# A change to a kernel

A Trainium2 kernel in Tile for eight cores. Each change is traced through the code before it is run; then its result is given, and at the end why.

## The inputs

From the reference program:

~~~python
D_MODEL = 2048
BATCH = 1
SEQ = 256
DEPTH = 1
D_CONV = 512
N_CONV_GROUPS = 4
D_ATT = 1024
N_HEADS = 8
HEAD_DIM = 128
D_CFM = 512
N_CFM_GROUPS = 4
D_MIX = D_CONV + D_ATT + D_CFM
D_IN = 3 * D_CONV + 3 * D_ATT + 2 * D_CFM
SHORT_CONV_W = 3
CFM_CONV_W = 31
MOBA_BLOCK = 256
MOBA_TOPK = 3
Q_CHUNK = 64
N_GROUPS = 4
EXPERTS_PER_GROUP = 8
N_EXPERTS = N_GROUPS * EXPERTS_PER_GROUP
TOPK_IN_GROUP = 2
D_EXPERT = 512
ROW_BLOCK = 128
EPS = 1e-6
NEG = -1e30
kernel_name = 'hymba_parallel_conv_moba_conformer_hmoe'
_drawn_inputs = setup_float32
def setup_float32(seed: int = 0) -> dict:
    key = jax.random.key(0)
    ks = jax.random.split(key, 20)
    L, D = DEPTH, D_MODEL
    def nrm(k, shape, scale):
        return jax.random.normal(k, shape, jnp.float32) * scale
    return {
        'x': nrm(ks[0], (BATCH, SEQ, D), 1.0),
        'norm1_g': 1.0 + nrm(ks[1], (L, D), 0.01),
        'w_in': nrm(ks[2], (L, D, D_IN), D ** -0.5),
        'conv_a_w': nrm(ks[3], (L, SHORT_CONV_W, D_CONV), SHORT_CONV_W ** -0.5),
        'conv_c_w': nrm(ks[4], (L, CFM_CONV_W, D_CFM), CFM_CONV_W ** -0.5),
        'conv_c_b': nrm(ks[5], (L, D_CFM), 0.01),
        'ln_c_g': 1.0 + nrm(ks[6], (L, D_CFM), 0.01),
        'ln_c_b': nrm(ks[7], (L, D_CFM), 0.01),
        'w_out': nrm(ks[8], (L, D_MIX, D), D_MIX ** -0.5),
        'norm2_g': 1.0 + nrm(ks[9], (L, D), 0.01),
        'router_g_w': nrm(ks[10], (L, D, N_GROUPS), D ** -0.5),
        'router_g_b': nrm(ks[11], (L, N_GROUPS), 0.01),
        'router_e_w': nrm(ks[12], (L, D, N_EXPERTS), D ** -0.5),
        'router_e_b': nrm(ks[13], (L, N_EXPERTS), 0.01),
        'w_gate': nrm(ks[14], (L, N_EXPERTS, D, D_EXPERT), D ** -0.5),
        'w_up': nrm(ks[15], (L, N_EXPERTS, D, D_EXPERT), D ** -0.5),
        'w_down': nrm(ks[16], (L, N_EXPERTS, D_EXPERT, D), D_EXPERT ** -0.5),
        'final_g': 1.0 + nrm(ks[17], (D,), 0.01),
    }
def setup_float32(seed=0):
    import zlib
    import numpy as np
    out = dict(_drawn_inputs(seed))
    spreads = {}
    factors = {'norm1_g': 2.909,
     'conv_c_b': 3.441,
     'ln_c_g': 14.004,
     'ln_c_b': 49.054,
     'norm2_g': 3.218,
     'router_g_b': 8.883,
     'router_e_b': 19.693,
     'final_g': 180.779}
    for name, (base, spread) in spreads.items():
        noise = np.random.default_rng([zlib.crc32(name.encode()), seed]).standard_normal(out[name].shape)
        drawn = base * np.exp(spread * noise) if base else spread * noise
        out[name] = __import__('jax').numpy.asarray(drawn.astype(out[name].dtype))
    for name, factor in factors.items():
        out[name] = (out[name] * factor).astype(out[name].dtype)
    return out
def setup_inputs():
    return {k: jnp.asarray(v).astype(jnp.bfloat16) for k, v in setup_float32(0).items()}
~~~

## The kernel

This version passes the check below. Parts that the changes do not touch are left out, as marked.

~~~python
import numpy as np
import concourse.bass as bass
from concourse import mybir
from concourse.libnrt import PhysicalAddress, get_dma_mask_from_physical, logical_to_physical_core_id
BF = mybir.dt.bfloat16
F16 = mybir.dt.float16
F32 = mybir.dt.float32
ALU = mybir.AluOpType
ACTF = mybir.ActivationFunctionType
AX = mybir.AxisListType
AXES = ("core_a", "core_b", "hbm")
EPS = 1e-6
C = 64
C0 = 64
NE = 4
NB = 3
def input_shard_spec():
    return {
        "conv_a_w": (None, None, AXES),
        "conv_c_w": (None, None, AXES),
        "conv_c_b": (None, AXES),
        "ln_c_g": (None, AXES),
        "ln_c_b": (None, AXES),
        "w_out": (None, None, AXES),
        "router_g_w": (None, AXES, None),
        "router_e_w": (None, AXES, None),
        "w_gate": (None, AXES, None, None),
        "w_up": (None, AXES, None, None),
        "w_down": (None, AXES, None, None),
    }
def _core_of_rank(arm, rank):
    phys = logical_to_physical_core_id(arm.logical - arm.logical % 8 + rank, arm.node_id_4)
    return PhysicalAddress.from_phys(phys), get_dma_mask_from_physical(arm.pa.phys, phys)
def _consts(nc):
    p = np.arange(128)
    grp = (p[:, None] // 4 == p[None, :] // 4).astype(np.float32) / 2048
    slope = np.zeros((8, 128, 2), np.float32)
    for r in range(8):
        slope[r, :, 0] = 2.0 ** (-(r + 1))
        slope[r, :, 1] = 32 * r
    return (
        nc.inline_tensor(grp.astype(np.float32), name="ktab_f"),
        nc.inline_tensor(slope.reshape(1024, 2), name="ktab_slope"),
    )
def kernel(tc, ins, outs):
    nc = tc.nc
    out = outs[0][0]
    tab_f, tab_slope = _consts(nc)
    sy, act, dve, pool_e, pe = nc.sync, nc.scalar, nc.vector, nc.gpsimd, nc.tensor
    stream = []
    def load(out_ap, in_ap, units=10):
        i = sy.dma_start(out=out_ap, in_=in_ap)
        size = 1
        for d in out_ap.shape:
            size *= d
        total = size = -(-size // 65536)
        for prev, psize in reversed(stream):
            total += psize
            if total > units:
                tc.add_manual_dep(
                    i.ins,
                    prev.ins.name,
                    mybir.DependencyInfo(mybir.DependencyClass.Sync, mybir.DependencyReason.DATA),
                    reason="stream depth",
                )
                break
        stream.append((i, size))
    with (
        tc.sbuf_pool(name="const", bufs=1) as cst,
        tc.sbuf_pool(name="wts", bufs=1) as wp,
    ):
        st_lg = cst.tile([128, 2, 37], F32, name="lg")
        xn_all = cst.tile([128, 2, 8, 256], BF, name="xn_all")
        identb = cst.tile([128, 128], BF, name="identb")
        tri = cst.tile([128, 128], BF, name="tri")
        sel = cst.tile([128, 16], BF, name="sel")
        iota_all = cst.tile([128, C], BF, name="iota_all")
        iota = cst.tile([128, C], BF, name="iota")
        identf = cst.tile([128, 128], F32, name="identf")
        grpf = cst.tile([128, 128], F32, name="grpf")
        own = cst.tile([128, 2, 32], BF, name="own")
        slope = cst.tile([128, 2], F32, name="slope")
        gT2 = cst.tile([128, 16], F32, name="gT2")
        rbias = cst.tile([128, 36], BF, name="rbias")
        gf = cst.tile([128, 512], BF, name="gf")
        onesb = cst.tile([128, 128], BF, name="onesb")
        onesf = cst.tile([128, 128], F32, name="onesf")
        x_sb = wp.tile([128, 2, 2048], BF, name="x_sb", tag="Xg0")
        xv = ins["x"][0].rearrange("(c p) d -> p c d", p=128)
        w12 = wp.tile([128, 16, 256], BF, name="w12", tag="Xg3")
        win = ins["w_in"][0].rearrange("(k p) c -> p k c", p=128)
        def load_x(q):
            load(x_sb[:, :, 512 * q : 512 * q + 512], xv[:, :, 512 * q : 512 * q + 512])
        def load_w12(q):
            load(w12[:, 4 * q : 4 * q + 4], win[:, 4 * q : 4 * q + 4, bass.ds(sec_sp, 256)])
        load_x(0)
        load_x(1)
        load_x(2)
        pid_sp = sy.partition_id()
        par_sp, duo_sp = pid_sp % 2, pid_sp // 2
        sec_sp = par_sp * 512 + duo_sp % 2 * 4096 + pid_sp // 4 * 256 + 512
        load_w12(0)
        load_x(3)
        load_w12(1)
        load_w12(2)
        load_w12(3)
        pid_dve = dve.partition_id()
        par_dve = pid_dve % 2
        par_pe = pe.partition_id() % 2
        pid_pool = pool_e.partition_id()
        epst = cst.tile([128, 1], F32, name="epst")
        act.preload_act_table_set("natural_log_exp_and_others")
        pool_e.memset(onesb[:], 1.0)
        pool_e.affine_select(out=identb[:], in_=onesb[:], pattern=[[-1, 128]], compare_op=ALU.is_equal, fill=0.0, base=0, channel_multiplier=1)
        pool_e.memset(epst[:], EPS)
        def rsqrt(dst, src, scale, part=slice(0, 128)):
            act.activation(dst, src, ACTF.Ln, bias=epst[part], scale=scale)
            act.activation(dst, dst, ACTF.Exp, scale=-0.5)
        pool_e.memset(onesf[:], 1.0)
        pool_e.tensor_copy(identf[:], identb[:])
        def load_expert(e, slot, depth=10, nk=2):
            gs = ins["w_gate"][0, e].rearrange("(p k) f -> p k f", p=128)
            us = ins["w_up"][0, e].rearrange("(p k) f -> p k f", p=128)
            ds_ = ins["w_down"][0, e].rearrange("(k p) f -> p k f", p=128)
            gt, dt_ = [], []
            for q in range(4):
                g = wp.tile([128, 2, 4, 512], BF, name="wgu", tag=f"{slot}g{q}")
                gt.append(g)
                for s in range(0, 4, nk):
                    k0 = 4 * q + s
                    load(g[:, 0, s : s + nk, :], gs[:, k0 : k0 + nk], depth)
                    load(g[:, 1, s : s + nk, :], us[:, k0 : k0 + nk], depth)
            for q in range(4):
                d = wp.tile([128, 4, 512], BF, name="wd", tag=f"{slot}d{q}")
                dt_.append(d)
                for s in range(0, 4, nk):
                    if e == 3 and q == 3:
                        load(d[:, :, 128 * s : 128 * s + 256], ds_[:, :, 512 * q + 128 * s : 512 * q + 128 * s + 256])
                    else:
                        load(d[:, s : s + nk], ds_[:, s : s + nk, 512 * q : 512 * q + 512], depth)
            return gt, dt_
        with tc.sbuf_pool(name="pa", bufs=1) as pa, tc.psum_pool(name="psd", bufs=1) as pd, tc.psum_pool(name="psa", bufs=7) as psp:
            def bank():
                return psp.tile([128, 512], F32, name="bk", tag="bk")
            def bankb():
                return psp.tile([128, 1024], BF, name="bkb", tag="bk")
            ln_src = pa.tile([1, 512], F32, name="ln_src")
            ln_dst = pa.tile([8, 512], F32, name="ln_dst")
            ac_src = pa.tile([128, 2, 256], BF, name="ac_src")
            ac_dst = pa.tile([128, 8, 2, 256], BF, name="ac_dst")
            yb_src = pa.tile([128, 256], F16, name="yb_src")
            yb_dst = pa.tile([128, 8, 256], F16, name="yb_dst")
            st_src = pa.tile([128, 2, 37], F32, name="st_src")
            st_dst = pa.tile([128, 8, 2, 37], F32, name="st_dst")
            xn_src = pa.tile([128, 2, 256], BF, name="xn_src")
            kvq = pa.tile([128, 3, 256], F32, name="kvq")
            t12 = pa.tile([128, 2, 256], F32, name="t12")
            cc_ctx = tc.collective(
                replica_groups=[list(range(8))],
                shared_outs=[ln_dst[:], ac_dst[:], yb_dst[:], st_dst[:], xn_all[:], kvq[:], t12[:]],
                sems=8,
            )
            cc = cc_ctx.__enter__()
            s_ln, s_ya, s_yb, s_st, s_xn, s_yc, s_pr, s_qd = cc.sems
            gv = pa.tile([16, 128], BF, name="gv")
            act.dma_start(out=gv[:], in_=ins["norm1_g"][0].rearrange("(k p) -> k p", p=128))
            wq = wp.tile([128, 8, 256], BF, name="wq", tag="Xd0")
            wx = [wp.tile([128, 8, 256], BF, name="wx_", tag=f"Xd{1 + h}") for h in range(2)]
            wb = wp.tile([128, 16, 64], BF, name="wb", tag="Xd3")
            for dst, off, wid in (
                (wb[:], 0, 64),
                (None, 2560, 256),
                (wq, 1536, 256),
            ):
                if off == 2560:
                    sy.dma_start(out=slope[:], in_=tab_slope[bass.ds(pid_sp * 128, 128), :])
                for h in range(2):
                    if off == 2560:
                        for g in range(0, 8, 4):
                            load(wx[h][:, g : g + 4], win[:, 8 * h + g : 8 * h + g + 4, bass.ds(par_sp * 1024 + duo_sp * 256 + off, 256)])
                    elif off == 1536:
                        for g in range(4 * h, 4 * h + 4, 2):
                            load(wq[:, g : g + 2], win[:, bass.ds(par_sp * 8 + g, 2), bass.ds(duo_sp * 256 + off, 256)])
                    else:
                        load(dst[:, 8 * h : 8 * h + 8], win[:, 8 * h : 8 * h + 8, bass.ds(pid_sp * wid + off, wid)])
            cw = pa.tile([31, 128], BF, name="cw")
            dve.memset(cw[:], 0.0)
            pool_e.dma_start(out=cw[28:31, 0:64], in_=ins["conv_a_w"][0])
            pool_e.dma_start(out=cw[:, 64:128], in_=ins["conv_c_w"][0])
            cvec = pa.tile([128, 3], BF, name="cvec")
            dve.memset(cvec[:], 0.0)
            for i, n in enumerate(("conv_c_b", "ln_c_g", "ln_c_b")):
                pool_e.dma_start(out=cvec[64:128, i : i + 1], in_=ins[n][0].rearrange("(p o) -> p o", o=1))
            rwa = pa.tile([128, 2, 4], BF, name="rwa")
            rwb = pa.tile([128, 2, 32], BF, name="rwb")
            pool_e.dma_start(out=rwa[:], in_=ins["router_g_w"][0].rearrange("(p m) e -> p m e", p=128))
            pool_e.dma_start(out=rwb[:], in_=ins["router_e_w"][0].rearrange("(p m) e -> p m e", p=128))
            rrow = pa.tile([1, 36], BF, name="rrow")
            pool_e.dma_start(out=rrow[:, 0:4], in_=ins["router_g_b"][0:1, :])
            pool_e.dma_start(out=rrow[:, 4:36], in_=ins["router_e_b"][0:1, :])
            g2l = pa.tile([128, 18], BF, name="g2l")
            pool_e.dma_start(
                out=g2l[:, 0:2],
                in_=ins["norm2_g"][0, bass.ds(pid_pool * 256, 256)].rearrange("(p m) -> p m", p=128),
            )
            pool_e.dma_start(out=g2l[:, 2:18], in_=ins["norm2_g"][0].rearrange("(p k) -> p k", p=128))
            gT = pa.tile([128, 16], F32, name="gT")
            cwT = pa.tile([128, 31], F32, name="cwT")
            cvf = pa.tile([128, 5], F32, name="cvf")
            R = pa.tile([128, 256], F32, name="R")
            hi = wp.tile([128, 16, 256], BF, name="hi", tag="Xg1")
            lo = wp.tile([128, 16, 256], BF, name="lo", tag="Xg2")
            scr = wp.tile([128, 2048], BF, name="scr", tag="Bd3")
            scr2 = wp.tile([128, 2048], BF, name="scr2", tag="Bd2")
            bias = pa.tile([128, 2, 256], F32, name="bias")
            g2f = pa.tile([128, 2], F32, name="g2f")
            rwg = pa.tile([128, 2, 36], F32, name="rwg")
            xl = pa.tile([128, 2, 256], BF, name="xl")
            xl_flat = xl[:].rearrange("p a b -> p (a b)")
            wac = pa.tile([128, 8, 256], BF, name="wac")
            wyb = pa.tile([128, 8, 256], BF, name="wyb")
            wo = ins["w_out"][0]
            for h in range(2):
                load(wac[0:64, 4 * h : 4 * h + 4], wo[256 * h : 256 * h + 256].rearrange("(r p) c -> p r c", p=64), 7)
                load(wac[64:128, 4 * h : 4 * h + 4], wo[1536 + 256 * h : 1792 + 256 * h].rearrange("(r p) c -> p r c", p=64), 7)
            for h in range(4):
                load(wyb[:, 2 * h : 2 * h + 2], wo[512 + 256 * h : 768 + 256 * h].rearrange("(r p) c -> p r c", p=128), 7)
            eA = load_expert(0, "A", 7, 1)
            def fpa(name, w=256):
                return pa.tile([128, w], F32, name=name)
            ms = tc.manual_schedule(engines={mybir.EngineType.PE, mybir.EngineType.Activation, mybir.EngineType.DVE, mybir.EngineType.Pool})
            ms.__enter__()
            cbuf = wp.tile([128, 4, 256], F32, name="cbuf", tag="Bd1")
            zbuf = wp.tile([128, 1024], F32, name="zbuf", tag="Bd0")
            zp, dr = zbuf[:, 0:286], zbuf[:, 512:768]
            pT = pa.tile([128, 2, 256], F32, name="pT")
            pool_e.memset(zp[:, 0:30], 0.0)
            pool_e.memset(pT[:, 1, 0:128], 0.0)
            pool_e.tensor_copy(cvf[:, 0:3], cvec[:])
            pool_e.tensor_scalar(cvf[:, 3:5], cvec[:, 1:3], -1.0, None, ALU.mult)
            pool_e.tensor_copy(g2f[:], g2l[:, 0:2])
            pool_e.tensor_copy(gT2[:], g2l[:, 2:18])
            for m in range(2):
                pool_e.tensor_scalar(rwg[:, m, 0:4], rwa[:, m], g2f[:, m : m + 1], None, ALU.mult)
                pool_e.tensor_scalar(rwg[:, m, 4:36], rwb[:, m], g2f[:, m : m + 1], None, ALU.mult)
            dps = pd.tile([128, 512], F32, name="dps")
            def warm(n):
                for _ in range(n):
                    pe.matmul(dps[:, 0:128], onesb[:], onesb[:], start=True, stop=True)
            def warm512(n):
                for _ in range(n):
                    pe.matmul(dps[:], onesb[:], xl_flat, start=True, stop=True)
            warm(20)
            gps = bankb()
            pe.transpose(gps[:, 0:16], gv[:], identb[0:16, 0:16])
            dve.tensor_copy(gT[:], gps[:, 0:16])
            dve.tensor_reduce(sel[:], identb[:].rearrange("p (b a) -> p a b", a=16), AX.X, ALU.max)
            p1 = bank()
            def xpose(k):
                xt = bankb()
                for c in range(2):
                    pe.transpose(xt[:, c * 128 : c * 128 + 128], x_sb[:, c, 128 * k : 128 * k + 128], identb[:])
                act.activation(hi[:, k], xt[:, 0:256], ACTF.Copy, scale=gT[:, k : k + 1])
                dve.scalar_tensor_tensor(lo[:, k], xt[:, 0:256], gT[:, k : k + 1], hi[:, k], ALU.mult, ALU.subtract)
            def pstep(ps, w, k, mcols=128):
                pe.matmul(ps[0:mcols, 0:256], w[:, k], hi[:, k], start=(k == 0), stop=False)
                pe.matmul(ps[0:mcols, 0:256], w[:, k], lo[:, k], start=False, stop=(k == 15))
            p2 = bank()
            ss = pa.tile([128, 2, 4], F32, name="ss")
            rstd = pa.tile([128, 2], F32, name="rstd")
            rstdq = pa.tile([128, 2], F32, name="rstdq")
            def square(q):
                cols = slice(512 * q, 512 * q + 512)
                act.activation(scr[:, cols], x_sb[:, 0, cols], ACTF.Square, accum_out=ss[:, 0, q : q + 1])
                dve.scalar_tensor_tensor(scr2[:, cols], x_sb[:, 1, cols], 1.0, x_sb[:, 1, cols], ALU.mult, ALU.mult, accum_out=ss[:, 1, q : q + 1])
            LAG = 5
            for k in range(16 + LAG):
                if k < 16:
                    xpose(k)
                if k in (7, 10, 13, 15):
                    square((7, 10, 13, 15).index(k))
                if k >= LAG:
                    pstep(p1, w12[:, :, 0:128], k - LAG)
                    pstep(p2, w12[:, :, 128:256], k - LAG)
            dve.tensor_reduce(rstd[:], ss[:], AX.X, ALU.add)
            rsqrt(rstd[:], rstd[:], 1.0 / 2048)
            for c in range(2):
                dve.tensor_scalar(dr[:, 128 * c : 128 * c + 128], identf[:], rstd[:, c : c + 1], None, ALU.mult)
            half = cbuf[:, 2:4]
            act.copy(half[:, 0], p1[:, 0:256])
            dve.tensor_copy(half[:, 1], p2[:, 0:256])
            act.preload_act_table_set("sigmoid_and_others")
            dve.tensor_scalar(rstdq[:], rstd[:], 128.0**-0.5, None, ALU.mult)
            dve.tensor_copy(xl[:], x_sb[:, :, bass.ds(pid_dve * 256, 256)])
            for arm in tc.SwitchCoreId([mybir.EngineType.Pool], n=128):
                rank = arm.logical % 8
                i, base = rank % 4, rank - rank % 4
                mine = t12[64 * (i // 2) : 64 * (i // 2) + 64, i % 2]
                for j in range(4):
                    part = half[64 * (j % 2) : 64 * (j % 2) + 64, j // 2]
                    if j != i:
                        dst, mask = _core_of_rank(arm, base + j)
                        cc.remote_dma(mine, part, remote_sem=s_qd, pid=dst.pnc, routing_id=dst.rid, dma_engine_mask=mask)
                pool_e.tensor_copy(mine, half[64 * (i % 2) : 64 * (i % 2) + 64, i // 2])
            cc.wait_inc(s_qd, 48, acquire=[t12[:]])
            rps = bank()
# ... lines 307 to 325 left out
            qbuf = wp.tile([128, 4, 256], F32, name="qbuf", tag="Bd3")
            pair_src, qT, vT = qbuf[:, 0:2], qbuf[:, 2], qbuf[:, 3]
            px = {}
            pq = {}
            def q_part(who, col, ks):
                for k in ks:
                    for i, t in enumerate((hi, lo)):
                        pe.matmul(pq[who][:, 0:256], wq[:, k, bass.ds(col, 128)], t[:, bass.ds(par_pe * 8 + k, 1)], start=(k + i == 0), stop=(k + i == 8))
# ... lines 334 to 342 left out
            v = pa.tile([128, 2, 128], F32, name="v")
            sc = [bank(), bank()]
            def value(c):
                pv = bank()
                pe.transpose(pv[:, 0:128], vT[:, 128 * c : 128 * c + 128], identf[:])
                return pv
# ... lines 349 to 351 left out
            sm = pa.tile([128, 2, 256], F32, name="sm")
            mx = pa.tile([128, 2, 3], F32, name="mx")
            ND = 20
# ... lines 355 to 389 left out
            xnT = pa.tile([128, 2, 256], F32, name="xnT")
# ... lines 391 to 406 left out
            def bstep(k):
                pe.matmul(p3[0:64, 0:256], wb[:, k], hi[:, k], start=(k == 0), stop=(k == 15))
                pe.matmul(p3[64:128, 0:256], wb[:, k], lo[:, k], start=(k == 0), stop=(k == 15))
# ... lines 410 to 466 left out
            for m in range(2):
                for r in range(8):
                    pe.matmul(xps[m][:, 0:256], wyb[:, r, bass.DynSlice(m, 128, step=2)], yb_dst[:, r], start=False, stop=False, skip_group_check=True)
            warm512(12)
            for m in range(2):
                for r in range(8):
                    for hl in range(2):
                        pe.matmul(xps[m][:, 0:256], wac[:, r, bass.DynSlice(m, 128, step=2)], ac_dst[:, r, hl], start=False, stop=(r == 7 and hl == 1), skip_group_check=True)
                if m == 0:
                    act.copy(xnT[:, m], xps[m][:, 0:256])
# ... lines 477 to 497 left out
        with (
            tc.sbuf_pool(name="pb", bufs=1) as pb,
            tc.psum_pool(name="psf", bufs=1) as psf,
            tc.psum_pool(name="psg", bufs=1) as psg,
            tc.psum_pool(name="psb", bufs=5) as psp,
        ):
            def bank():
                return psp.tile([128, 512], F32, name="bk", tag="bk")
            def bankb():
                return psp.tile([128, 1024], BF, name="bkb", tag="bk")
            eX = load_expert(2, "X")
            eC = load_expert(3, "A")
            load(grpf[:], tab_f[:])
            load(gf[:], ins["final_g"].rearrange("(o j f) -> o j f", o=1, j=4).to_broadcast([32, 4, 512]))
            experts = [eA, eB, eX, eC]
            order = {mybir.EngineType.PE, mybir.EngineType.Activation, mybir.EngineType.DVE}
# ... lines 514 to 516 left out
            rstd2 = cst.tile([128, 2], F32, name="rstd2")
# ... lines 518 to 520 left out
            gm = cst.tile([128, 2, 1], F32, name="gm")
            dve.tensor_reduce(gm[:], lg[:, :, 0:4], AX.X, ALU.max)
            eg = cst.tile([128, 2, 4], F32, name="eg")
            dve.tensor_tensor(eg[:], lg[:, :, 0:4], gm[:].to_broadcast([128, 2, 4]), ALU.subtract)
            pen = cst.tile([128, 2, 4], F32, name="pen")
            dve.tensor_scalar(pen[:], eg[:], 0.0, -1e30, ALU.is_lt, ALU.mult)
            act.activation(eg[:], eg[:], ACTF.Exp)
            le = cst.tile([128, 2, 32], F32, name="le")
            mx8 = cst.tile([128, 2, 8], F32, name="mx8")
# ... lines 530 to 537 left out
            lel = cst.tile([128, 2, NE], F32, name="lel")
            dve.tensor_copy(lel[:], le[:, :, bass.ds(pid_dve * NE, NE)])
            m1 = cst.tile([128, 2, NE], F32, name="m1")
            m2 = cst.tile([128, 2, NE], F32, name="m2")
            A = cst.tile([128, 2, NE], F32, name="A")
            Ab = cst.tile([128, 2, NE], BF, name="Ab")
            G = cst.tile([128, 2, NE], F32, name="G")
# ... lines 545 to 554 left out
            pos = cst.tile([128, 2, NE], F32, name="pos")
# ... lines 556 to 558 left out
            P = pb.tile([128, 2, NE, C], BF, name="P")
            GPd = pb.tile([128, 2, 3, 2, C], BF, name="GPd")
# ... lines 561 to 566 left out
            def gates():
                pg = cst.tile([128, 2, 1], F32, name="pg")
                dve.tensor_reduce(pg[:], eg[:], AX.X, ALU.add)
                e2 = cst.tile([128, 2, 1], F32, name="e2")
                dve.tensor_tensor(e2[:], mx8[:, :, 1:2], mx8[:, :, 0:1], ALU.subtract)
                act.activation(e2[:], e2[:], ACTF.Exp)
                gg = cst.tile([128, 2, 2], F32, name="gg")
# ... lines 574 to 579 left out
                cmax = cst.tile([128, 1], F32, name="cmax")
                cint = cst.tile([128, 1], mybir.dt.int32, name="cint")
                pos_x = cst.tile([128, 2, NB, NE], F32, name="pos_x")
                g_x = cst.tile([128, 2, NB, NE], F32, name="g_x")
# ... lines 584 to 589 left out
            h2T = pb.tile([128, 16, NE, C], BF, name="h2T")
            xnf = xn_all[:].rearrange("p c r f -> p c (r f)")
            fin = psf.tile([128, 512], F32, name="fin")
            fin2 = psf.tile([128, 512], F32, name="fin2")
# ... lines 594 to 598 left out
                        xnf[:, c, 512 * j : 512 * j + 512],
                        start=(c == 0),
                        stop=True,
                        tile_position=(0, 32 * j),
                        skip_group_check=True,
                    )
            xown = pb.tile([128, 512], BF, name="xown")
            for k in range(16):
                if k == 6:
                    gates()
                hp_ = bank()
                for c in range(2):
                    pe.matmul(hp_[:, 0 : NE * C], xnf[:, c, bass.DynSlice(k, 128, step=16)], P[:, c].rearrange("p e s -> p (e s)"), start=(c == 0), stop=(c == 1))
                dst = h2T[:, k].rearrange("p e s -> p (e s)")
                if k % 2 == 0 or k == 9:
                    act.activation(dst, hp_[:, 0 : NE * C], ACTF.Copy, scale=gT2[:, k : k + 1])
                else:
                    dve.tensor_scalar(dst, hp_[:, 0 : NE * C], gT2[:, k : k + 1], None, ALU.mult)
            act.copy(xown[:], fin[:])
            G, cint, pos_x, g_x = gate_tiles
            for c in range(2):
                for e in range(2):
                    pool_e.tensor_scalar(GPd[:, c, 0, e], iota[:], pos[:, c, e : e + 1], G[:, c, e : e + 1], ALU.is_equal, ALU.mult)
                for e in range(2, NE):
                    pool_e.tensor_scalar(GPd[:, c, e - 1], iota[:, None, :].to_broadcast([128, 2, C]), pos[:, c, e : e + 1], G[:, c, e : e + 1], ALU.is_equal, ALU.mult)
            gpt = pb.tile([128, 3, 256], BF, name="gpt")
            ms.__exit__(None, None, None)
            ms = tc.manual_schedule(engines=order)
            ms.__enter__()
            def by_owner(ap, order):
                return ap.rearrange(f"p {order} -> p c s a", c=2, s=8, a=16)
            y01 = pb.tile([128, 4, 512], BF, name="y01")
            y_sb = pb.tile([128, 2, 4, 256], BF, name="y_sb")
            def gate(gu, tag="hT0"):
                sg = pb.tile([128, 256], F32, name="sg")
                sl = act.activation(sg[:], gu[:, 0:256], ACTF.Silu)
                hb = pb.tile([128, 256], BF, name="hb", tag="b" + tag)
                dve.tensor_tensor(hb[:], sg[:], gu[:, 256:512], ALU.mult)
                return hb, sl, tag
            def turn(hb_):
                hb, sl, tag = hb_
                ht = bankb()
                for fi in range(2):
                    pe.transpose(ht[:, 128 * fi : 128 * fi + 128], hb[:, 128 * fi : 128 * fi + 128], identb[:])
                hT = pb.tile([128, 2, 2, C], BF, name="hT", tag=tag)
                dve.tensor_copy(hT[:].rearrange("p a b s -> p (a b s)"), ht[:, 0:256])
                return hT, sl
            def activate(gu, tag="hT0"):
                return turn(gate(gu, tag))
            def gu_step(gu, lhs, rhs, k):
                for h in range(2):
                    pe.matmul(gu[64 * h : 64 * h + 64, :], lhs, rhs[:, :, 256 * h : 256 * h + 256], start=(k == 0), stop=(k == 15))
            def gate_up_mm(e, gu=None, ks=range(16)):
                wgt, _ = experts[e]
                gu = gu or bank()
                for k in ks:
                    gu_step(gu, h2T[:, k, e], wgt[k // 4][:, :, k % 4], k)
                return gu
            def down(w, hT, dst, i):
                yp = bank()
                for f in range(4):
                    h, fi = f // 2, f % 2
                    for dh in range(2):
                        pe.matmul(yp[64 * dh : 64 * dh + 64, 0:256], hT[:, fi, h], w[:, f, 256 * dh : 256 * dh + 256], start=(f == 0), stop=(f == 3))
                if i % 2:
                    act.copy(dst, yp[:, 0:256])
                else:
                    dve.tensor_copy(dst, yp[:, 0:256])
            hb0 = gate(gate_up_mm(0, psg.tile([128, 512], F32, name="gu0", tag="g")))
            gu1 = gate_up_mm(1, ks=range(0, 8))
            gps2 = bankb()
            for e in range(3):
                for c in range(2):
                    pe.transpose(gps2[:, e * 256 + c * 128 : e * 256 + c * 128 + 128], GPd[:, c, e].rearrange("p u s -> p (u s)"), identb[:])
            for e in range(3):
                act.copy(by_owner(gpt[:, e], "(c s a)"), by_owner(gps2[:, 256 * e : 256 * e + 256], "(s c a)"))
            gate_up_mm(1, gu1, range(8, 16))
            hTs = [turn(hb0)[0]]
            hb1 = gate(gu1, "hT1")
            gu2 = gate_up_mm(2, ks=range(0, 8))
            hTs.append(turn(hb1)[0])
            for q in range(4):
                yp = bank()
                for f in range(4):
                    h, fi = f // 2, f % 2
                    for e in range(2):
                        pe.matmul(yp[64 * e : 64 * e + 64, :], hTs[e][:, fi, h], experts[e][1][q][:, f], start=(f == 0), stop=(f == 3))
                if q % 2:
                    act.copy(y01[:, q], yp[:])
                else:
                    dve.tensor_copy(y01[:, q], yp[:])
            gate_up_mm(2, gu2, range(8, 16))
            hb2 = gate(gu2, "hT1")
            sel4 = pb.tile([128, 4, 2, 128], BF, name="sel4")
            pool_e.memset(sel4[:], 0.0)
            for j in range(4):
                for c in range(2):
                    pool_e.tensor_copy(sel4[:, j, c, 64 * c : 64 * c + 64].rearrange("p (i j) -> p i j", j=4)[:, :, j], sel[:])
            perm = pb.tile([128, 128], BF, name="perm")
            pool_e.tensor_copy(perm[:].rearrange("p (i j) -> p j i", j=4), identb[:].rearrange("p (j i) -> p j i", j=4))
            extra = wp.tile([128, 2, 2048], BF, name="extra", tag="Bg3")
            pool_e.memset(extra[:], 0.0)
            ms.__exit__(None, None, None)
            load_max = nc.values_load(cint[0:1, 0:1], min_val=0, max_val=256, skip_runtime_bounds_check_because="a count of 256 tokens")
            with tc.If(load_max > C0, preferred_fallthrough_block=False):
                with tc.For_i(0, NB, 1) as b, tc.For_i(0, NE, 1) as e:
                    i = b * NE + e
                    sel_x = pb.tile([128, 2, 2], F32, name="sel_x")
                    dve.tensor_copy(sel_x[:, :, 0:1], pos_x[:].rearrange("p c b e -> p c (b e)")[:, :, bass.ds(i, 1)])
                    dve.tensor_copy(sel_x[:, :, 1:2], g_x[:].rearrange("p c b e -> p c (b e)")[:, :, bass.ds(i, 1)])
                    px = pb.tile([128, 2, C], BF, name="px")
                    gx = pb.tile([128, 2, 2, C], BF, name="gx")
                    for c in range(2):
                        dve.tensor_scalar(px[:, c], iota_all[:], sel_x[:, c, 0:1], rstd2[:, c : c + 1], ALU.is_equal, ALU.mult)
                        dve.tensor_scalar(
                            gx[:, c], iota_all[:, None, :].to_broadcast([128, 2, C]), sel_x[:, c, 0:1], sel_x[:, c, 1:2], ALU.is_equal, ALU.mult
                        )
                    gxt = pb.tile([128, 256], BF, name="gxt")
                    gxp = bankb()
                    for c in range(2):
                        pe.transpose(gxp[:, 128 * c : 128 * c + 128], gx[:, c].rearrange("p u s -> p (u s)"), identb[:])
                    act.copy(by_owner(gxt[:], "(c s a)"), by_owner(gxp[:, 0:256], "(s c a)"))
                    gs = ins["w_gate"][0, bass.ds(e, 1)].rearrange("o (p k) f -> p (o k) f", p=128)
                    us = ins["w_up"][0, bass.ds(e, 1)].rearrange("o (p k) f -> p (o k) f", p=128)
                    ds_ = ins["w_down"][0, bass.ds(e, 1)].rearrange("o (k p) f -> p (o k) f", p=128)
                    hz = pb.tile([128, 512], BF, name="hz")
                    dve.memset(hz[:], 0.0)
                    gu = bank()
                    pe.matmul(gu[:], hz[:, 0:128], hz[:], start=True, stop=True, skip_group_check=True)
                    with tc.For_i(0, 8, 1) as k2:
                        wx = wp.tile([128, 2, 2, 512], BF, name="wx", tag="Bd0")
                        pool_e.dma_start(out=wx[:, :, 0, :], in_=gs[:, bass.ds(k2 * 2, 2)])
                        pool_e.dma_start(out=wx[:, :, 1, :], in_=us[:, bass.ds(k2 * 2, 2)])
                        gsel = pb.tile([128, 2], F32, name="gsel")
                        dve.tensor_copy(gsel[:], gT2[:, bass.ds(k2 * 2, 2)])
                        hx = pb.tile([128, 2, C], BF, name="hx")
                        for kk in range(2):
                            hp_ = bank()
                            for c in range(2):
                                pe.matmul(hp_[:, 0:C], xnf[:, c, bass.DynSlice(k2 * 2 + kk, 128, step=16)], px[:, c], start=(c == 0), stop=(c == 1))
                            dve.tensor_scalar(hx[:, kk], hp_[:, 0:C], gsel[:, kk : kk + 1], None, ALU.mult)
                        for kk in range(2):
                            for h in range(2):
                                pe.matmul(
                                    gu[64 * h : 64 * h + 64, :], hx[:, kk], wx[:, kk, :, 256 * h : 256 * h + 256], start=False, stop=True, skip_group_check=True
                                )
                    hT, _ = activate(gu)
                    with tc.For_i(0, 4, 1) as qx:
                        dx = wp.tile([128, 4, 512], BF, name="dx", tag="Bd2")
                        pool_e.dma_start(out=dx[:], in_=ds_[:, :, bass.ds(qx * 512, 512)])
                        yx = pb.tile([128, 256], BF, name="yx")
                        down(dx, hT, yx[:], 1)
                        xb = [bank(), bank()]
                        for c in range(2):
                            for dh in range(2):
                                hs = slice(64 * dh, 64 * dh + 64)
                                pe.matmul(
                                    xb[dh][:, 256 * c : 256 * c + 256],
                                    gxt[hs, 128 * c : 128 * c + 128],
                                    yx[hs],
                                    start=(c == 0),
                                    stop=True,
                                    skip_group_check=True,
                                )
                        for dh in range(2):
                            o = extra[:, :, bass.ds(qx * 512 + 256 * dh, 256)]
                            dve.tensor_tensor(o, xb[dh][:].rearrange("p (c f) -> p c f", c=2), o, ALU.add)
            ms = tc.manual_schedule(engines=order)
            ms.__enter__()
            def scatter01(banks, q):
                for c in range(2):
                    for dh in range(2):
                        pe.matmul(
                            banks[dh][:, 256 * c : 256 * c + 256],
                            gpt[:, 0, 128 * c : 128 * c + 128],
                            y01[:, q, 256 * dh : 256 * dh + 256],
                            start=(c == 0),
                            stop=True,
                            skip_group_check=True,
                        )
            def scatter(banks, e, q, off, w, first):
                for c in range(2):
                    for dh in range(2):
                        hs = slice(64 * dh, 64 * dh + 64)
                        pe.matmul(
                            banks[dh][:, w * c : w * c + w],
                            gpt[hs, e - 1, 128 * c : 128 * c + 128],
                            y_sb[hs, e - 2, q, off : off + w],
                            start=(first[dh] and c == 0),
                            stop=True,
                            skip_group_check=True,
                        )
            gu3 = psg.tile([128, 512], F32, name="gu3", tag="g")
            accs = [[bank(), bank()]]
            scatter01(accs[0], 0)
            hT2, _ = turn(hb2)
            def evac(q):
                scatter(accs[q], 2, q, 0, 256, (False, False))
                for dh in range(2):
                    o = extra[:, :, 512 * q + 256 * dh : 512 * q + 256 * dh + 256]
                    dve.tensor_tensor(o, accs[q][dh][:].rearrange("p (c f) -> p c f", c=2), o, ALU.add)
            down(experts[2][1][0], hT2, y_sb[:, 0, 0], 1)
            accs.append([bank(), bank()])
            scatter01(accs[1], 1)
            evac(0)
            down(experts[2][1][1], hT2, y_sb[:, 0, 1], 1)
            gate_up_mm(3, gu3, range(0, 4))
            evac(1)
            for q in (2, 3):
                accs.append([bank(), bank()])
                scatter01(accs[q], q)
                down(experts[2][1][q], hT2, y_sb[:, 0, q], 1)
                gate_up_mm(3, gu3, range(4 * q - 4, 4 * q))
                evac(q)
            ms.__exit__(None, None, None)
            rs_dst = wp.tile([128, 4, 2, 512], BF, name="rs_dst", tag="Bg0")
            rs_src = wp.tile([128, 4, 2, 512], BF, name="rs_src", tag="Bg1")
            fall = wp.tile([128, 8, 512], BF, name="fall", tag="Bg2")
            fo = pb.tile([128, 512], BF, name="fo")
            pool_e.memset(fall[:], 0.0)
            with tc.collective(
                replica_groups=[list(range(8))],
                shared_outs=[rs_dst[:], fall[:]],
                sems=13,
            ) as cc:
                f1 = pb.tile([128, 2], F32, name="f1")
                ms = tc.manual_schedule(engines=order)
                ms.__enter__()
                gu = gate_up_mm(3, gu3, range(12, 16))
                fs = pb.tile([128, 512], BF, name="fs")
                fg = pb.tile([128, 512], F32, name="fg")
                pieces = [(q, 0, 512) for q in range(3)] + [(3, 0, 256), (3, 256, 256)]
                def start3(i):
                    q, off, wid = pieces[i]
                    w = wid // 2
                    col = 512 * q + off
                    acc = [bank(), bank()]
                    if i >= 1:
                        pe.matmul(acc[0][:, 0 : 2 * w], identb[:], extra[:, :, col : col + w], start=True, stop=True, skip_group_check=True)
                    return acc
                def down3(i, acc):
                    q, off, wid = pieces[i]
                    w = wid // 2
                    wd = experts[3][1][q]
                    yp = bank() if i % 2 else psg.tile([128, 512], F32, name="yp3", tag="g")
                    for f in range(4):
                        h, fi = f // 2, f % 2
                        for dh in range(2):
                            pe.matmul(
                                yp[64 * dh : 64 * dh + 64, 0:w], hT[:, fi, h], wd[:, f, off + w * dh : off + w * dh + w], start=(f == 0), stop=(f == 3)
                            )
                    act.copy(y_sb[:, 1, q, off // 2 : off // 2 + w], yp[:, 0:w])
                def view(t, i):
                    q, off, wid = pieces[i]
                    return t[:, q].rearrange("p c f -> p (c f)")[:, 2 * off : 2 * off + 2 * wid].rearrange("p (c f) -> p c f", c=2)
                def fold(i):
                    j, off, wid = pieces[i]
                    dst = view(rs_dst, i)
                    for h in range(off // 256, (off + wid) // 256):
                        for c in range(2):
                            pe.matmul(
                                halves[h], sel4[:, j, c], dst[:, c, 256 * h - off : 256 * h - off + 256], start=False, stop=True, skip_group_check=True
                            )
                accs = [start3(0), start3(1)]
                def warm(n):
                    for _ in range(n):
                        pe.matmul(accs[0][0][:], onesb[:], xnf[:, 0, 0:512], start=True, stop=True, skip_group_check=True)
                hb3 = gate(gu)
                warm(1)
                hT, sl = turn(hb3)
# ... lines 869 to 873 left out
                tc.add_manual_dep(
# ... lines 875 to 907 left out
                r3 = pb.tile([128, 1], F32, name="r3")
# ... lines 909 to 926 left out
~~~

## The check

Each version is built for the chip and then run in the instruction-level simulator with its race detector on. The run must end, and the outputs must be finite and agree with the reference within bounds. A version can fail by a data race, a semaphore race, a deadlock, NaN or inf, wrong values, a read of memory that it has not written, or a refusal by the build. The simulator fills memory that was never written with NaN and refuses most reads of bytes that still belong to an earlier tile. Tile gives a tile its slot at its first write; tiles of one tag take their slots in the order in which the code first writes them, while other ready work may be reordered; a deadlock over slots is found when the kernel is built.

## Change 1, to the kernel above

~~~diff
--- before.py
+++ after.py
@@ -96,11 +96,11 @@
         load_x(0)
         load_x(1)
         load_x(2)
+        load_x(3)
         pid_sp = sy.partition_id()
         par_sp, duo_sp = pid_sp % 2, pid_sp // 2
         sec_sp = par_sp * 512 + duo_sp % 2 * 4096 + pid_sp // 4 * 256 + 512
         load_w12(0)
-        load_x(3)
         load_w12(1)
         load_w12(2)
         load_w12(3)
@@ -221,10 +221,10 @@
             wyb = pa.tile([128, 8, 256], BF, name="wyb")
             wo = ins["w_out"][0]
             for h in range(2):
-                load(wac[0:64, 4 * h : 4 * h + 4], wo[256 * h : 256 * h + 256].rearrange("(r p) c -> p r c", p=64), 7)
-                load(wac[64:128, 4 * h : 4 * h + 4], wo[1536 + 256 * h : 1792 + 256 * h].rearrange("(r p) c -> p r c", p=64), 7)
+                load(wac[0:64, 4 * h : 4 * h + 4], wo[256 * h : 256 * h + 256].rearrange("(r p) c -> p r c", p=64), 8)
+                load(wac[64:128, 4 * h : 4 * h + 4], wo[1536 + 256 * h : 1792 + 256 * h].rearrange("(r p) c -> p r c", p=64), 8)
             for h in range(4):
-                load(wyb[:, 2 * h : 2 * h + 2], wo[512 + 256 * h : 768 + 256 * h].rearrange("(r p) c -> p r c", p=128), 7)
+                load(wyb[:, 2 * h : 2 * h + 2], wo[512 + 256 * h : 768 + 256 * h].rearrange("(r p) c -> p r c", p=128), 8)
             eA = load_expert(0, "A", 7, 1)
             def fpa(name, w=256):
                 return pa.tile([128, w], F32, name=name)
@@ -687,8 +687,6 @@
                     act.copy(y01[:, q], yp[:])
                 else:
                     dve.tensor_copy(y01[:, q], yp[:])
-            gate_up_mm(2, gu2, range(8, 16))
-            hb2 = gate(gu2, "hT1")
             sel4 = pb.tile([128, 4, 2, 128], BF, name="sel4")
             pool_e.memset(sel4[:], 0.0)
             for j in range(4):
@@ -765,6 +763,8 @@
                             dve.tensor_tensor(o, xb[dh][:].rearrange("p (c f) -> p c f", c=2), o, ALU.add)
             ms = tc.manual_schedule(engines=order)
             ms.__enter__()
+            gate_up_mm(2, gu2, range(8, 16))
+            hb2 = gate(gu2, "hT1")
             def scatter01(banks, q):
                 for c in range(2):
                     for dh in range(2):
~~~

### Trace

1. The diff, in order.
 - Hunk 1: `load_x(3)` moves ahead of the `pid_sp` lines and `load_w12(0)`. It touches x_sb (Xg0) and the SP stream list.
 - Hunk 2: the `wac` and `wyb` loads take depth 8 instead of 7.
 - Hunks 3 and 4: `gate_up_mm(2, gu2, range(8, 16))` and `hb2 = gate(gu2, "hT1")` move from before `sel4` to after the `tc.If`, into the manual schedule that opens there. They touch the gu2 bank (tag bk, 5 slots), sg, bhT1, h2T and the Xg weights.

2. Hunk 1. Does a name or a count break? `load_x(q)` uses only x_sb and xv, both defined; `sec_sp` is still set before `load_w12(0)`. An x quarter is 128·2·512 = 131072 elements, 2 units; a w12 quarter is also 2. After x0..x3 and w12(0) the total is 10, not above 10, so there is no edge. w12(1) counts 2+2+2+2+2+2 = 12 on reaching x0 and waits on x0. Every edge points backwards, and the bytes are the same.

3. Hunk 2. Each wac part is 64·4·256 = 65536 elements, 1 unit, as is each wyb part of 128·2·256. The walk now stops one unit later, so the edge falls on an equal or older DMA. Does this edge protect data? Its reason is "stream depth"; wac and wyb are new pa tiles, and their readers follow through Tile's own tracking. The Trainium skill says that DMAs on one queue do not complete in order, but no reader here relies on that order. Harmless.

4. Does gu2, now live across the If, exhaust tag bk? First writes run gu1, gps2, ht (hb0), gu2, ht (hb1), yp0..yp3, with gu0 in psg. In the old text gu2 already outlived five later tiles (ht, yp0..yp3) before its gate, so a strict five-slot ring would have put yp3 on gu2's slot. Slots come from a free pool, so gu2 holds one and four remain.

5. Count the If body with four slots. gxp takes one and is freed by `act.copy`. gu takes one for the k2 loop; each trip, k2 = 0, 4 or 7, needs hp_ twice, both freed by `tensor_scalar`. At most gxp, gu, hp_, hp_ = 4. After `gate` reads gu, `turn` takes ht. In qx = 0..3, yp, xb[0] and xb[1] make 3. No tile in the body waits for gu2's release, so the late gate cannot close a cycle.

6. Does gu2's partial sum survive? k = 0..7 ran with start at k = 0; k = 8..15 use start=False and stop at 15. The Trainium skill says start clears bits over the bank and the quadrants written. h = 0 and h = 1 write partitions 0-63 and 64-127, separate quadrants. The If's `start=True` matmuls go to other banks, because gu2 is still live. The bits stay set and accumulation continues.

7. Are the operands still there? `experts[2]` is eX in Xg0..Xg3; the If body writes Bd0, Bd2 and `extra` in Bg3. h2T has no later writer. `For_i ... as e` and `gu = bank()` rebind Python names, yet the moved call passes 2 and gu2 explicitly, and `experts`, `h2T` and `gu_step` are not rebound.

8. sg and the hb tags have one slot. The If's `activate(gu)` uses sg, bhT0 and hT0; the moved gate uses sg and bhT1. hb1 was read by `turn(hb1)` before the q loop, so bhT1 is free. hTs[1] in hT1 is last read in the q loop; `turn(hb2)` follows.

9. The manual schedule after the `tc.If`. PE order is now gu2 k = 8..15, scatter01 into two banks, `turn(hb2)`, down, two more banks. Bank needs: gu2 + 2 = 3, then ht makes 4 at most, and gu2 is freed by the gate that ht needs anyway. gu3 is in psg, whose gu0 was read long before. `evac(0)` frees the first pair as before. No cycle.

10. eC waits for readers of A tags, which end in the q loop before the If, so no wait of these loads needs the moved matmuls. The hidden part of gates feeds cint, which the diff leaves alone.

11. Weighing: the riskiest access is the resumed accumulation into gu2 across a run-time branch. It closes on the live tile holding its own bank and on four free slots covering a body that needs four at most. Nothing found fails; the forecast is a pass.

Verdict before the run: it passes the check (chance of passing: 88 in 100).

### Result

The version deadlocked.

~~~text
concourse.bass_interp.DeadlockException: Deadlock detected!
Tile bkb_2048 (needed by I-2013, BassTileConditionalBlock from kernel.py::701) is waiting for a slot of tag 'bk' of pool 'psb' (bufs=5); only 1 of that tag's slots is held (by bk_1929), but this control-flow block can't start until as many are free as its body uses.
If the tiles on a line above must be live at the same time, raise bufs= for their tag or give some of them another tag.
Core 0, ins I-2147, InstActivation from kernel.py::634 deadlocked waiting for instruction I-2087, InstActivation from kernel.py::634 to start in instruction I-2147
Core 0, ins I-2149, InstTensorTensor from kernel.py::636 deadlocked waiting for instruction I-2147, InstActivation from kernel.py::634 to complete in instruction I-2149
Core 0, ins I-2153, InstMatmult from kernel.py::771 deadlocked waiting for instruction I-2091, InstMatmult from kernel.py::642 to start in instruction I-2153
Core 0, ins I-2153, InstMatmult from kernel.py::771 deadlocked waiting for instruction I-2123, InstMatmult from kernel.py::753 to start in instruction I-2153
Core 0, ins I-2154, InstMatmult from kernel.py::771 deadlocked waiting for instruction I-2153, InstMatmult from kernel.py::771 to start in instruction I-2154
Core 0, ins I-2155, InstMatmult from kernel.py::771 deadlocked waiting for instruction I-2091, InstMatmult from kernel.py::642 to start in instruction I-2155
Core 0, ins I-2155, InstMatmult from kernel.py::771 deadlocked waiting for instruction I-2154, InstMatmult from kernel.py::771 to start in instruction I-2155
Core 0, ins I-2155, InstMatmult from kernel.py::771 deadlocked waiting for instruction I-2123, InstMatmult from kernel.py::753 to start in instruction I-2155
Core 0, ins I-2156, InstMatmult from kernel.py::771 deadlocked waiting for instruction I-2154, InstMatmult from
~~~

## Trying a fix

The message says that the If at line 701 wants a slot of tag `bk` in pool `psb` for `bkb_2048`, likely `gxp`. Of the 5 slots one is held, by `bk_1929`, yet the block starts only when as many are free as its body uses, so the 4 free ones are too few and the body uses 5. The counts of steps 5 and 6 took a peak of four live tiles for that reservation. Moving `gate_up_mm(2, gu2, range(8, 16))` and `hb2 = gate(gu2, "hT1")` behind the If set it off: `gu2` keeps its slot until that gate, which stands behind the If. The last line is cut. A repair can keep `gu2` outside `bk`. Tag `g` of `psg` is idle between the gate of `gu0` and the first write of `gu3`; no other printed `bk` tile spans the If.

~~~diff
--- before.py
+++ after.py
@@ -676,5 +676,5 @@
             hTs = [turn(hb0)[0]]
             hb1 = gate(gu1, "hT1")
-            gu2 = gate_up_mm(2, ks=range(0, 8))
+            gu2 = gate_up_mm(2, psg.tile([128, 512], F32, name="gu2", tag="g"), range(0, 8))
             hTs.append(turn(hb1)[0])
             for q in range(4):
~~~

With `gu2` in `psg`, all 5 `bk` slots can be free at the If. The single `g` slot serves `gu0`, `gu2`, `gu3` and `yp3` in write order: `gu0` is gated before `gu2` starts, and the moved gate precedes the first matmul into `gu3`. PSUM stays at 2 + 1 + 5 = 8 banks. The remaining risk is a second fault in carrying the open accumulation across the branch; it looks small, since the body uses no `g` tile. Chance of passing: 88 in 100.

The patched version passed the check.

The run confirms that freeing the `bk` slot across the `tc.If` ends the deadlock; the patched version was not run on a chip. "The counts of steps 5 and 6" is false: step 5 alone counts the body's tiles. The patch cures the fault for the check, keeps both moved lines and gives up no printed overlap. The load hunks stand in the patched version and passed with it, though they were not run alone. No other printed place needs mending.

## Why change 1 failed

The deciding rule comes from the message: a control-flow block cannot start until as many slots are free as its body uses for the tiles that it first writes. A slot held for a reader that waits for the block closes a cycle when it leaves fewer free than that: the reader waits for the block and the block for the slot. Before the change, `hb2 = gate(gu2, "hT1")` stood ahead of the `tc.If`, so the slot came free without the block.

On a chip. The build stops while the instructions are being ordered, so no program exists and nothing reaches a chip.

The trace in hindsight. Step 5 went wrong: "Count the If body with four slots", ending in "the late gate cannot close a cycle". It replayed the body tile by tile, freeing each slot as it went. That assumed the body could draw slots one at a time while an outer tile kept the fifth.

A Tile `If` is scheduled as one discrete unit. The printed sites, from `gxp = bankb()` to `xb = [bank(), bank()]`, write eight bk tiles against `bufs=5`: gxp, gu, two hp_, ht, yp and two xb. That was reason to ask what the whole block reserves.

Step 4 correctly saw gu2 living across the If and left four slots, but passed the question to that replay. Step 11 rested on the same count. Step 9's bank counts start after the block, a point the build never reaches. The patched version keeps the late gate and passes, so holding a sum across the branch, step 6's question, was not the fault.

To carry over. When a change moves a tile's last reader from before a `tc.If` to after it, check whether the tile holds a slot of a tag that the body also uses: the slots for the tiles that the body first writes must be free before the block starts, whatever its step-by-step peak.
